# A change to a kernel

A Trainium2 kernel in Tile. Each change is traced through the code before it is run; then its result is given, and at the end why.

## The inputs

From the reference program:

~~~python
D_MODEL = 1024
BATCH = 1
SEQ = 128
DEPTH = 2
DEC_BATCH = 1
DEC_SEQ = 1024
PAST_LEN = 128
GRID_W = 64
HEAD_DIM = 64
N_ATT_HEADS = 4
ATT_WIDTH = N_ATT_HEADS * 2 * HEAD_DIM
N_FOURIER_GROUPS = 4
FOURIER_GROUP_DIM = 64
FOURIER_WIDTH = N_FOURIER_GROUPS * FOURIER_GROUP_DIM
N_GMLP_HEADS = 4
GMLP_HEAD_DIM = 64
GMLP_WIDTH = N_GMLP_HEADS * GMLP_HEAD_DIM
CHUNK = 128
MIX_WIDTH = ATT_WIDTH + FOURIER_WIDTH + GMLP_WIDTH
IN_WIDTH = 4 * ATT_WIDTH + 2 * FOURIER_WIDTH + 3 * GMLP_WIDTH
ROPE_THETA = 10000.0
DEEPNORM_ALPHA = (2.0 * DEPTH) ** 0.25
DEEPNORM_BETA = (8.0 * DEPTH) ** -0.25
LN_EPS = 1e-5
RMS_EPS = 1e-5
BLOCK_Q = 128
kernel_name = 'hybrid_diffattn_fnet_gmlp_flow_step'
_drawn_inputs = setup_inputs
def setup_inputs(seed: int = 0) -> dict:
    key = jax.random.key(seed)
    ks = jax.random.split(key, 20)
    f32 = jnp.float32
    def nrm(k, shape, s):
        return jax.random.normal(k, shape, f32) * s
    return {
        'x_prompt': nrm(ks[0], (BATCH, SEQ, D_MODEL), 1.0),
        'x_sample': nrm(ks[1], (DEC_BATCH, DEC_SEQ, D_MODEL), 1.0),
        'c': nrm(ks[2], (DEC_BATCH, D_MODEL), 1.0),
        'cache_k': nrm(ks[3], (DEC_BATCH, DEPTH, N_ATT_HEADS, PAST_LEN, 2 * HEAD_DIM), 1.0),
        'cache_v': nrm(ks[4], (DEC_BATCH, DEPTH, N_ATT_HEADS, PAST_LEN, 2 * HEAD_DIM), 1.0),
        'c_ctx': nrm(ks[5], (D_MODEL,), 1.0),
        'w_ada': nrm(ks[6], (DEPTH, D_MODEL, 3 * D_MODEL), D_MODEL ** -0.5),
        'b_ada': nrm(ks[7], (DEPTH, 3 * D_MODEL), 0.02),
        'w_in': nrm(ks[8], (DEPTH, D_MODEL, IN_WIDTH), D_MODEL ** -0.5),
        'w_out': nrm(ks[9], (DEPTH, MIX_WIDTH, D_MODEL), DEEPNORM_BETA * MIX_WIDTH ** -0.5),
        'lam_q1': nrm(ks[10], (DEPTH, HEAD_DIM), 0.1),
        'lam_k1': nrm(ks[11], (DEPTH, HEAD_DIM), 0.1),
        'lam_q2': nrm(ks[12], (DEPTH, HEAD_DIM), 0.1),
        'lam_k2': nrm(ks[13], (DEPTH, HEAD_DIM), 0.1),
        'subln_w': 1.0 + nrm(ks[14], (DEPTH, 2 * HEAD_DIM), 0.02),
        'fourier_w': nrm(ks[15], (DEPTH, N_FOURIER_GROUPS, FOURIER_GROUP_DIM, FOURIER_GROUP_DIM), FOURIER_GROUP_DIM ** -0.5),
        'gmlp_ws': nrm(ks[16], (DEPTH, N_GMLP_HEADS, CHUNK, CHUNK), CHUNK ** -0.5),
        'gmlp_bs': nrm(ks[17], (DEPTH, N_GMLP_HEADS, CHUNK), 0.02),
        'ln_g': 1.0 + nrm(ks[18], (DEPTH, D_MODEL), 0.02),
        'ln_b': nrm(ks[19], (DEPTH, D_MODEL), 0.02),
    }
def setup_inputs(seed=0):
    import zlib
    import numpy as np
    out = dict(_drawn_inputs(seed))
    spreads = {}
    factors = {'cache_k': 6.319,
     'cache_v': 5.984,
     'lam_q1': 8.0,
     'lam_k1': 8.0,
     'lam_q2': 5.034,
     'lam_k2': 4.164,
     'subln_w': 8.0,
     'gmlp_bs': 8.0}
    for name, (base, spread) in spreads.items():
        noise = np.random.default_rng([zlib.crc32(name.encode()), seed]).standard_normal(out[name].shape)
        drawn = base * np.exp(spread * noise) if base else spread * noise
        out[name] = __import__('jax').numpy.asarray(drawn.astype(out[name].dtype))
    for name, factor in factors.items():
        out[name] = (out[name] * factor).astype(out[name].dtype)
    return out
~~~

## The kernel

This version passes the check below. Parts that the changes do not touch are left out, as marked.

~~~python
import math
from contextlib import ExitStack
import numpy as np
import concourse.bass as bass
import concourse.tile as tile
from concourse import mybir
from concourse._compat import with_exitstack
F32 = mybir.dt.float32
F32R = mybir.dt.float32r
AF = mybir.ActivationFunctionType
ALU = mybir.AluOpType
AX = mybir.AxisListType
D = 1024
L = 2
H = 4
SEQ_S = 1024
SEQ_P = 128
NT = 9
TOK = 1152
CH = 384
KT = 8
ALPHA = (2.0 * L) ** 0.25
LN_EPS = 1e-5
RMS_EPS = 1e-5
LAM_INIT = [0.8 - 0.6 * math.exp(-0.3 * l) for l in range(L)]
SWAP = [k ^ 16 for k in range(32)]
PACE = 2
SHARE = [0.75, 1.25, 1, 1]
EARLY, LATE = 200, 0
MODS_POOL = (1, 4, 7)
MHEAD = 2
MFILL = 450
TAIL = 4
START_X = (1, 2, 0, 1, 1, 1, 1, 2)
START_W = (0, 0, 1, 2, 0, 0, 0, 0)
H_POOL = ()
AFF = 3
NACT = ()
NEARLY = 6
FILL = [1600, 1500, 1500, 2950]
U_Q, U_K, U_V, U_G, U_F, U_GF, U_U, U_VM, U_GM = 0, 4, 8, 12, 16, 18, 20, 22, 24
X_TAGS = {"wr": ("wraw", "woraw", "wada", "tabr", "mr", "ba"), "z": ("zz", "sh", "gt", "vT", "gmt", "gmg", "fot", "vs", "bd", "pqp", "ws", "kc", "vc", "Pp", "modacc"), "Q": ("Q", "bdr", "wsr", "h32"),
          "sq": ("sq", "wft", "dftp", "msq", "bds", "cb")}
X_BUFS = {"wr": 2, "z": 3, "Q": 2, "sq": 3, "X": 2}
X_TAGS = {n: t for t, names in X_TAGS.items() for n in names}
def f(ap):
    return ap.bitcast(F32)
@with_exitstack
def backbone_step(ctx, tc, xs, xp, cT, w_ada, b_ada, w_in, w_out, ckT, cv, lamv, wf, wsT, bsT,
                  ln_g, ln_b, cst, rope, dft, y_s, y_p, new_k, new_v):
    nc = tc.nc
    pe, dve, act, pool, sp = nc.tensor, nc.vector, nc.scalar, nc.gpsimd, nc.sync
    cp = ctx.enter_context(tc.tile_pool(name="cp", bufs=1))
    hp = ctx.enter_context(tc.tile_pool(name="hp", bufs=1))
    wp = ctx.enter_context(tc.tile_pool(name="wp", bufs=3))
    bp = ctx.enter_context(tc.tile_pool(name="bp", bufs=1))
    st = ctx.enter_context(tc.tile_pool(name="st", bufs=4))
    ps = ctx.enter_context(tc.tile_pool(name="ps", bufs=1, space=bass.MemoryType.PSUM))
    dr = ctx.enter_context(tc.tile_pool(name="dr", bufs=1, space=bass.MemoryType.DRAM))
    def psS(shape=(128, 3, 512), name="S"):
        return ps.tile(list(shape), F32, name=name, tag="S", bufs=2)
    def psM(shape=(128, 512), name="mm"):
        return ps.tile(list(shape), F32, name=name, tag="mm", bufs=2)
    def tW(shape, name="w", dt=F32R):
        return wp.tile(list(shape), dt, name=name, tag="W", bufs=3)
    def tX(shape, name="x", dt=F32):
        tag = X_TAGS.get(name, "X")
        return wp.tile(list(shape), dt, name=name, tag=tag, bufs=X_BUFS[tag])
    def tB(tag, shape, name, dt=F32R):
        return bp.tile(list(shape), dt, name=name, tag=tag, bufs=2)
    def tR(shape=(128, TOK), name="r", dt=F32):
        return bp.tile(list(shape), dt, name=name, tag="R", bufs=3)
    def tP(shape=(128, TOK), name="p", dt=F32):
        return bp.tile(list(shape), dt, name=name, tag="P", bufs=3)
    def tA(shape=(128, 2, NT, 256), name="a", dt=F32R):
        return bp.tile(list(shape), dt, name=name, tag="A", bufs=1)
    def small(shape, name, bufs=3, dt=F32):
        return st.tile(list(shape), dt, name=name, tag=name, bufs=bufs)
    cs = cp.tile([128, 256], F32, name="cs")
    sp.dma_start(cs, cst[:, 0:256])
    ident, onesm = cs[:, 0:128], cs[:, 128:256]
    rp = cp.tile([128, 2, SEQ_S], F32, name="rp")
    epsr = cp.tile([128, 1], F32, name="epsr")
    halfn = cp.tile([128, 1], F32, name="halfn")
    dve.memset(epsr, RMS_EPS)
    dve.memset(halfn, -0.5)
    sel2 = cp.tile([128, 2, 2], F32, name="sel2")
    dve.memset(sel2, 0.0)
    for c in range(2):
        dve.memset(sel2[:, c, c:c + 1], 1.0)
    csil = cp.tile([128, KT, 2], F32, name="csil")
    cb = tX([128, 34], "cb")
    modT = [cp.tile([128, 2, KT, 2], F32, name=f"modT{l}") for l in range(L)]
    gate_d = dr.tile([L, 2, D], F32, name="gate_d")
    x1_d = [dr.tile([128, D], F32, name=f"x1_{t}") for t in range(NT)]
    mix_d = [dr.tile([128, NT, 6, 128], F32, name=f"mix_{l}") for l in range(L)]
    neglam = cp.tile([128, L], F32, name="neglam")
    subs = cp.tile([128, L], F32, name="subs")
    qlo = [cp.tile([128, 2, 128], F32R, name=f"qlo{i}") for i in range(2)]
    qps = [cp.tile([128, 2, 128], F32, name=f"qp{i}") for i in range(2)]
    for t in qlo + qps:
        pool.memset(t if t.dtype == F32 else f(t), 0.0)
    def silu_c():
        sp.dma_start(cb, cT)
        c_in = cb[:, 0:16]
        e = tX([128, KT * 2], "gt")
        t = act.activation(e, c_in, AF.Tanh, scale=0.5)
        with tc.issue_after(t.ins):
            act.preload_act_table_set("natural_log_exp_and_others")
        dve.tensor_scalar(e, e, 0.5, 0.5, op0=ALU.mult, op1=ALU.add)
        c2 = csil.rearrange("p k c -> p (k c)")
        dve.tensor_tensor(c2, c_in, e, op=ALU.mult)
    def small_consts():
        lt = tB("K", [128, 512], "lamt", F32)
        sp.dma_start(lt, lamv.partition_broadcast(128))
        pr = tB("V", [128, 256], "lamp", F32)
        dve.tensor_tensor(pr, lt[:, 0:256], lt[:, 256:512], op=ALU.mult)
        s = tX([128, 4], "gt")
        dve.tensor_reduce(s, pr.rearrange("p (a d) -> p a d", a=4), axis=AX.X, op=ALU.add)
        act.activation(s, s, AF.Exp)
        for l in range(L):
            dve.scalar_tensor_tensor(neglam[:, l:l + 1], s[:, L + l:L + l + 1], -LAM_INIT[l], s[:, l:l + 1],
                                     op0=ALU.add, op1=ALU.subtract)
            dve.tensor_scalar(subs[:, l:l + 1], cb[:, 32 + l:33 + l], -0.5 * (1.0 - LAM_INIT[l]), None, op0=ALU.mult)
    def mods_bias(l, part):
        ba = tX([2, D], "ba")
        sp.dma_start(ba, b_ada[l, part * D:(part + 1) * D].partition_broadcast(2))
        return ba
    def mods_finish(l, part, acc, ba):
        for n in range(2):
            dve.tensor_tensor(ba[:, n * 512:(n + 1) * 512], acc[n], ba[:, n * 512:(n + 1) * 512], op=ALU.add)
        if part == 2:
            sp.dma_start(gate_d[l], ba)
            return
        pt = psM((128, KT, 2), "modt")
        for kt in range(KT):
            pe.transpose(pt[:, kt, :], ba[:, kt * 128:(kt + 1) * 128], ident[0:2, 0:2])
        if part == 1:
            dve.tensor_scalar(modT[l][:, 1], pt, 1.0, None, op0=ALU.add)
        else:
            dve.tensor_copy(modT[l][:, 0], pt)
    def mods(l, part):
        acc = [tX([128, D], "macc") for _ in range(2)]
        for kt in range(KT):
            w = tX([128, D], "wada")
            sp.dma_start(w, w_ada[l, kt * 128:(kt + 1) * 128, part * D:(part + 1) * D])
            for c in range(2):
                k = csil[:, kt, c:c + 1]
                if kt == 0:
                    dve.tensor_scalar(acc[c], w, k, None, op0=ALU.mult)
                elif c == 1 and kt in MODS_POOL:
                    act.activation(w, w, AF.Copy, scale=k)
                    pool.tensor_tensor(acc[c], acc[c], w, op=ALU.add)
                else:
                    dve.scalar_tensor_tensor(acc[c], w, k, acc[c], op0=ALU.mult, op1=ALU.add)
            yield 1000
        ba = mods_bias(l, part)
        mres = psS((2, 2, 512), "mres")
        for n in range(2):
            for c in range(2):
                pe.matmul(mres[:, n], lhsT=sel2[:, c], rhs=acc[c][:, n * 512:(n + 1) * 512], start=c == 0, stop=c == 1)
        mods_finish(l, part, [mres[:, n] for n in range(2)], ba)
        yield 1000
    def norm_stats(src, parts=2):
        bs = small([128, 4, 6], "bns", 2)[:, :parts]
        for i in range(parts):
            dve.bn_stats(bs[:, i], src[:, i * D // parts:(i + 1) * D // parts])
        mv = small([128, 2], "mv")
        dve.bn_aggr(mv, bs)
        rs = small([128, 2], "rs")
        dve.tensor_scalar(rs[:, 0:1], mv[:, 1:2], LN_EPS, None, op0=ALU.add)
        pool.tensor_tensor(rs[:, 1:2], rs[:, 0:1], halfn, op=ALU.pow)
        return mv[:, 0:1], rs[:, 1:2]
    def normalize(dst, src, on_act=False):
        mu, rstd = norm_stats(src)
        if on_act:
            nb = small([128, 1], "nb")
            dve.scalar_tensor_tensor(nb, mu, -1.0, rstd, op0=ALU.mult, op1=ALU.mult)
            act.activation(dst, src, AF.Identity, bias=nb, scale=rstd)
        else:
            dve.tensor_scalar(dst, src, mu, rstd, op0=ALU.subtract, op1=ALU.mult)
    x68 = []
    def load_x0(t):
        if t in (5, 6, 8):
            if t == 6:
                x68.append(tB("K", (128, 2, D), "x0", F32))
            xn = tX((128, D), "x0") if t == 5 else x68[0][:, t // 8]
        else:
            xn = (tR if t % 2 else tP)((128, D), "x0")
        sp.dma_start(xn, xp if t == 8 else xs[t * 128:(t + 1) * 128])
        return xn
    Hc = {}
    def new_h(c):
        Hc[c] = hp.tile([128, 2, KT, CH], F32R, name=f"H{c}", tag=f"H{c}", bufs=1)
    def make_h(l, t, xn):
        cnd = 1 if t == 8 else 0
        c, o = t // 3, (t % 3) * 128
        for half in range(2):
# ... lines 199 to 213 left out
            pool.tensor_tensor(lo, h32, f(hi), op=ALU.subtract)
    def make_h_pair(l, c, kp, xs3, h32):
        if c == 1 and kp % 2 == 0:
            pts = [psM((128, CH), "xt") for _ in range(2)]
# ... lines 218 to 236 left out
    def start(proj):
        raw = [hp.tile([128, 3, KT, 256], F32, name="wa", tag=f"H{c}", bufs=1) for c in (1, 2)]
# ... lines 239 to 244 left out
        def project(q):
            for kt in (2 * q, 2 * q + 1):
                for i in range(3):
                    for n, (a, b) in enumerate(((0, 0), (0, 1), (1, 0))):
                        pe.matmul(z[:, i, :CH], lhsT=proj.w[i][:, a, kt, :], rhs=Hc[0][:, b, kt, :],
                                  start=kt == 0 and n == 0, stop=kt == KT - 1 and n == 2)
# ... lines 251 to 297 left out
        for kp in range(4):
            make_h_pair(0, 2, kp, xn[6:9], h2[:, kp % 2])
    def load_unit(l, u, hi, lo, eng=pool, name="wraw"):
        raw = tX([128, KT, 128], name)
        sp.dma_start(raw, w_in[l, u].rearrange("p (k m) -> p k m", k=KT))
        act.activation(hi, raw, AF.Copy)
        eng.tensor_tensor(lo, raw, f(hi), op=ALU.subtract)
    def load_w128(l, u, name="wraw"):
        w = tW([128, 2, KT, 128], "w128")
        load_unit(l, u, w[:, 0], w[:, 1], name=name)
        return w
    def load_w256(l, u):
        whi, wlo = tW([128, KT, 256], "whi"), tW([128, KT, 256], "wlo")
        for j in range(2):
            load_unit(l, u + j, whi[:, :, j * 128:(j + 1) * 128], wlo[:, :, j * 128:(j + 1) * 128], dve if j else pool)
        return whi, wlo
    def mm_dims(w, c, late=None):
        z = psM((128, CH), "z")
        n = 0
        for kt in range(KT):
            for a, b in ((0, 0), (0, 1), (1, 0)):
                pe.matmul(z, lhsT=w[:, a, kt, :], rhs=Hc[c][:, b, kt, :], start=n == 0, stop=n == 23)
                n += 1
            if kt == 3 and late:
                late()
            yield 486
        return z
    def mm_tok(w, ts):
        z = psM((128, len(ts), 256), "zt")
        for i, t in enumerate(ts):
            c, o = t // 3, (t % 3) * 128
            n = 0
            for kt in range(KT):
                for a in range(2):
                    pe.matmul(z[:, i, :], lhsT=Hc[c][:, a, kt, o:o + 128],
                              rhs=w[0][:, kt, :], start=n == 0, stop=False)
                    n += 1
                yield 218
            for kt in range(KT):
                pe.matmul(z[:, i, :], lhsT=Hc[c][:, 0, kt, o:o + 128],
                          rhs=w[1][:, kt, :], start=False, stop=kt == KT - 1)
                if kt % 2:
                    yield 218
        return z
    def silu_to(dst, z, tmp):
        act.activation(tmp, z, AF.Exp, scale=-1.0)
        act.activation(tmp, tmp, AF.Ln, bias=1.0)
        act.activation(tmp, tmp, AF.Exp, scale=-1.0)
        dve.tensor_tensor(dst, z, tmp, op=ALU.mult)
    def rotate(z, c, scale, dst, prompt):
        n = CH if c < 2 else 256
        zz = tX([128, CH], "zz")
        sh = tX([128, CH], "sh")
        act.activation(zz, z, AF.Copy, scale=scale)
# ... lines 352 to 361 left out
    def split_k(K, sl, src):
        for m, a, b in ((0, 0, 64), (1, 64, 0)):
            act.activation(K[a:a + 64, m, sl], src[a:a + 64], AF.Copy)
            pool.tensor_tensor(K[b:b + 64, m, sl], src[a:a + 64], f(K[a:a + 64, m, sl]), op=ALU.subtract)
    res = {}
    class KUnit:
        def __init__(self, l, h):
            self.u = (l, U_K + h)
            self.l, self.h = l, h
        def begin(self):
            K = self.K = tB("K", [128, 2, TOK], "K")
            kp = self.kp = small([128, 128], "kp", 2)
            kc = tX([128, 128], "kc")
            sp.dma_start(kc, ckT[self.l, self.h])
            split_k(K, slice(SEQ_S, TOK), kc)
            res["k", self.l, self.h] = K, kp
        def chunk(self, c, z):
            r = rotate(z, c, 1.0, None, [(self.kp, slice(0, 128))])
            split_k(self.K, slice(c * CH, c * CH + r.shape[1]), r)
            if c == 2:
                sp.dma_start(new_k[self.l, self.h], self.kp)
    class QUnit:
        def __init__(self, l, h):
            self.u = (l, U_Q + h)
            self.key = ("q", l, h)
        def begin(self):
            self.r, self.p = tR(name="qr"), qps[self.key[2] % 2]
            res[self.key] = self.r, self.p
        def chunk(self, c, z):
            halves = [slice(64 * m, 64 * m + 64) for m in range(2)]
            rotate(z, c, 0.125, self.r, [(self.p[r, m], r) for m, r in enumerate(halves)])
    class VUnit:
        def __init__(self, l, h):
            self.u = (l, U_V + h)
            self.l, self.h = l, h
        def begin(self):
            V = self.V = tB("V", [128, 2, NT, 128], "V")
            self.vp = small([128, 128], "vp", 2)
            vc = tX([128, 128], "vc")
            sp.dma_start(vc, cv[self.l, self.h])
            act.activation(V[:, 0, 8], vc, AF.Copy)
            pool.tensor_tensor(V[:, 1, 8], vc, f(V[:, 0, 8]), op=ALU.subtract)
            res["v", self.l, self.h] = V, self.vp
        def chunk(self, c, z):
            vT = tX([128, CH], "vT")
            act.activation(vT, z, AF.Copy)
            return lambda: self.turn(c, vT)
        def turn(self, c, vT):
            V = self.V
            pt = psM((128, 3, 128), "vt")
            for j in range(3):
                pe.transpose(pt[:, j], vT[:, j * 128:(j + 1) * 128], ident)
            n = 3 if c < 2 else 2
            sl = slice(3 * c, 3 * c + n)
            act.activation(V[:, 0, sl], pt[:, :n], AF.Copy)
            if c == 2:
                act.activation(self.vp, pt[:, 2], AF.Copy)
                sp.dma_start(new_v[self.l, self.h], self.vp)
            dve.tensor_tensor(V[:, 1, sl], pt[:, :n], f(V[:, 0, sl]), op=ALU.subtract)
    class GUnit:
        def __init__(self, l, u, key):
            self.u = (l, u)
            self.key = key
        def begin(self):
            self.gs = res[self.key] = tR(name="gs")
        def chunk(self, c, z):
            silu_to(self.gs[:, c * CH:(c + 1) * CH], z, tX([128, CH], "gt"))
    finished = set()
    class Units:
        def __init__(self, units):
            self.units, self.w, self.loaded = units, {}, 0
        def load_to(self, i, name="wraw"):
            while self.loaded <= min(i, len(self.units) - 1):
                self.w[self.loaded] = load_w128(*self.units[self.loaded].u, name)
                self.loaded += 1
        def gen(self, which, together=False, chunks=(0, 1, 2)):
            late = None
            for g in ([which] if together else [[i] for i in which]):
                self.load_to(g[-1])
                if chunks[0] == 0:
                    for i in g:
                        self.units[i].begin()
                for c in chunks:
                    for i in g:
                        z = yield from mm_dims(self.w[i], c, late)
                        with tc.high_priority(offset=LATE):
                            late = self.units[i].chunk(c, z)
                        if c == chunks[0] and i == g[0]:
                            self.load_to(g[-1] + 1)
                        yield 0
                for i in g if chunks[-1] == 2 else ():
                    del self.w[i]
                    finished.add(self.units[i].u)
            if late:
                late()
    class Stream:
        def __init__(self, *gens):
            self.gens, self.debt = list(gens), 0.0
        def fill(self, ns):
            self.debt += ns
            while self.gens and self.debt > 0:
                try:
                    self.debt -= next(self.gens[0])
                except StopIteration:
                    self.gens.pop(0)
            if not self.gens:
                self.debt = 0.0
        def until(self, *units):
            while self.gens and not finished.issuperset(units):
                self.debt = 0.0
                self.fill(1)
        def drain(self):
            self.fill(float("inf"))
            self.debt = 0.0
    def softmax_diff(l, p1, p2, zz, name):
        rz = small([128, 2], "rz")
        dve.reciprocal(rz, zz)
        pool.tensor_scalar(p2, p2, rz[:, 1:2], neglam[:, l:l + 1], op0=ALU.mult, op1=ALU.mult)
        return dve.scalar_tensor_tensor(p1, p1, rz[:, 0:1], p2, op0=ALU.mult, op1=ALU.add)
    def square_o(o, n):
        sq = tX([128, 256], "sq")
        act.activation(sq[:, :n], o, AF.Square)
        return sq
    def finish_o(l, o, ms, sq, n, gs, sl):
        pe.matmul(ms, lhsT=onesm, rhs=sq[:, :n], start=True, stop=True)
        dve.scalar_tensor_tensor(gs[:, sl], o, subs[:, l:l + 1], gs[:, sl], op0=ALU.mult, op1=ALU.mult)
        m = tX([128, 256], "msq")[:, :n]
        act.activation(m, ms, AF.Identity, bias=epsr)
        act.activation(sq[:, :n], m, AF.Ln)
        act.activation(sq[:, :n], sq[:, :n], AF.Exp, scale=-0.5)
        pool.tensor_tensor(m, m, sq[:, :n], op=ALU.mult)
        pool.tensor_tensor(m, m, sq[:, :n], op=ALU.mult)
        pool.tensor_tensor(gs[:, sl], gs[:, sl], sq[:, :n], op=ALU.mult)
        dve.scalar_tensor_tensor(gs[:, sl], m, 3.0, gs[:, sl], op0=ALU.subtract, op1=ALU.mult)
    class Head:
        def __init__(self, l, h):
            self.l, self.h = l, h
            (self.K, self.kp), (self.qr, self.qp) = (res.pop((n, l, h)) for n in "kq")
        def begin_values(self):
            (self.V, self.vp), self.gs = (res.pop((n, self.l, self.h)) for n in "vg")
        def pack(self, p):
            qr, qs = self.qr, slice(p * 256, p * 256 + 256)
            Q = self.Q = tX([128, 2, 256], "Q", F32R)
            act.activation(Q[0:64, 0], qr[0:64, qs], AF.Copy)
            act.activation(Q[64:128, 0], qr[0:64, qs], AF.Copy)
            act.activation(Q[64:128, 1], qr[64:128, qs], AF.Copy)
            act.activation(Q[0:64, 1], qr[64:128, qs], AF.Copy)
            return Q
        def low(self, i, Q):
            ql = slice((i % 2) * 128, (i % 2) * 128 + 128)
            for m in range(2):
                r = slice(64 * m, 64 * m + 64)
                pool.tensor_tensor(qlo[i % 2][r, m], self.qr[r, i * 128:(i + 1) * 128], f(Q[r, m, ql]), op=ALU.subtract)
        def score(self, Q, i, m, zz):
            S, K = psS(), self.K
            ql = slice((i % 2) * 128, (i % 2) * 128 + 128)
            for e, q in enumerate((Q[:, m, ql], qlo[i % 2][:, m])):
                for n in range(3):
                    pe.matmul(S[:, n, :CH], lhsT=q, rhs=K[:, m, n * CH:(n + 1) * CH], start=e == 0, stop=e == 1)
            nm = small([128, 1], "nm", 4)
            dve.tensor_reduce(nm, S[:, :, :CH], axis=AX.XY, op=ALU.max, negate=True)
            P = tP(name="P")
            act.activation(P.rearrange("p (c k) -> p c k", c=3), S[:, :, :CH], AF.Exp, bias=nm,
                           accum_out=zz[:, m:m + 1])
            return P
        def transpose(self, i, a):
            if i % 2 == 0:
                self.A = tA()
            T = psS((128, 3, 4, 128), "T")
            ql = slice((i % 2) * 128, (i % 2) * 128 + 128)
            for kt in range(NT):
                pe.transpose(T[:, kt // 3, kt % 3, :], a[:, kt * 128:(kt + 1) * 128], ident)
            hi = self.A[:, 0, :, ql].rearrange("p (c k) q -> p c k q", c=3)
            lo = self.A[:, 1, :, ql].rearrange("p (c k) q -> p c k q", c=3)
            act.activation(hi, T[:, :, 0:3], AF.Copy)
            dve.tensor_tensor(lo, T[:, :, 0:3], f(hi), op=ALU.subtract)
        def values(self, p):
            pv = psS((128, 2, 256), "pv")
            for kt in range(NT):
                for e, (a, b) in enumerate(((0, 0), (0, 1), (1, 0))):
                    pe.matmul(pv[:, 0, :], lhsT=self.V[:, a, kt, :], rhs=self.A[:, b, kt, :],
                              start=kt == 0 and e == 0, stop=kt == 8 and e == 2)
            sq = square_o(pv[:, 0], 256)
            return lambda: finish_o(self.l, pv[:, 0], pv[:, 1], sq, 256, self.gs, slice(p * 256, (p + 1) * 256))
        def store(self):
            sp.dma_start(mix_d[self.l][:, :, self.h, :], self.gs.rearrange("p (t k) -> p t k", t=NT))
        def prompt(self):
            l = self.l
            nm = small([128, 2], "nmp", 2)
            zz = small([128, 2], "zzp", 2)
            P = tX([128, 2, 128], "Pp")
            for m in range(2):
                S = psM((128, 128), "sp")
                pe.matmul(S, lhsT=self.qp[:, m], rhs=self.kp, start=True, stop=True)
                dve.tensor_reduce(nm[:, m:m + 1], S, axis=AX.X, op=ALU.max, negate=True)
                act.activation(P[:, m], S, AF.Exp, bias=nm[:, m:m + 1], accum_out=zz[:, m:m + 1])
                yield 0.5 * PACE
            softmax_diff(l, P[:, 0], P[:, 1], zz, "p")
            yield 0.5 * PACE
            pt = psM((128, 128), "atp")
            pe.transpose(pt, P[:, 0], ident)
            aT = P[:, 1]
            act.activation(aT, pt, AF.Copy)
            yield 0.5 * PACE
            pv = psM((128, 2, 128), "pvp")
            pe.matmul(pv[:, 0], lhsT=self.vp, rhs=aT, start=True, stop=True)
            sq = square_o(pv[:, 0], 128)
            yield 0.5 * PACE
            finish_o(l, pv[:, 0], pv[:, 1], sq, 128, self.gs, slice(SEQ_S, TOK))
    def attention(l, fill):
        hd = Qn = None
        turn = None
        done = None
        side = Stream()
        for n in range(8 * H + 2):
            h, i = min(n // 8, H - 1), n % 8
            if n < 8 * H:
                if i == 0:
                    fill.until((l, U_K + h), (l, U_Q + h), (l, U_V + h))
                    hd = Head(l, h)
                    Qn = hd.pack(0)
                    hd.low(0, Qn)
                if i % 2 == 0:
                    Q = Qn
                zz = small([128, 2], "zz2", 4)
                with tc.high_priority(offset=EARLY):
                    p1 = hd.score(Q, i, 0, zz)
                if i < 7:
                    hd.low(i + 1, Qn)
                with tc.high_priority(offset=EARLY):
                    side.fill(1)
                yield h, 0
                with tc.high_priority(offset=EARLY):
                    p2 = hd.score(Q, i, 1, zz)
                if i % 2 == 0 and i < 6:
                    Qn = hd.pack(i // 2 + 1)
                with tc.high_priority(offset=EARLY):
                    side.fill(1)
                yield h, 1
            if done:
                if done[1] == 0:
                    fill.until((l, U_G + done[0].h))
                    done[0].begin_values()
                with tc.high_priority(offset=EARLY):
                    finish = done[0].values(done[1])
                with tc.high_priority(offset=EARLY):
                    side.fill(1)
                yield h, 2
                with tc.high_priority(offset=EARLY):
                    finish()
                if done[1] == 0:
                    side.gens.append(done[0].prompt())
                if done[1] == 3:
                    with tc.high_priority(offset=EARLY):
                        side.drain()
                    done[0].store()
                done = None
            if turn:
# ... lines 620 to 623 left out
                    done = th, ti // 2
                turn = None
                with tc.high_priority(offset=EARLY):
                    side.fill(1)
                yield h, 3
            if n < 8 * H:
                with tc.high_priority(offset=EARLY):
                    softmax_diff(l, p1, p2, zz, "s")
                turn = hd, i, p1
    TG = [[0, 1], [2, 3], [4, 5], [6, 7], [8]]
    def local_u(l):
        ug = res["u", l] = tB("V", [128, NT, 256], "ug", F32)
        w = load_w256(l, U_U)
        for ts in TG:
            z = yield from mm_tok(w, ts)
            act.activation(ug[:, ts[0]:ts[-1] + 1], z, AF.Copy)
        w = load_w256(l, U_GM)
        for ts in TG:
            z = yield from mm_tok(w, ts)
            t = tX([128, 2, 256], "gmt")[:, :len(ts)]
            g = tX([128, 2, 256], "gmg")[:, :len(ts)]
            silu_to(g, z, t)
            sl = ug[:, ts[0]:ts[-1] + 1]
            pool.tensor_tensor(sl, sl, g, op=ALU.mult)
    def local_vm(l):
        vm = res["vm", l] = tB("K", [128, NT, 256], "vm", F32)
        w = load_w256(l, U_VM)
        for ts in TG:
            z = yield from mm_tok(w, ts)
            n = len(ts) * H
            v = vm[:, ts[0]:ts[-1] + 1]
            act.activation(v, z, AF.Copy)
            mv = small([128, 2 * H, 2], "mvv", 2)
            rs = small([128, 2 * H], "rsv", 2)
            for i in range(n):
                b6 = small([128, 6], "b6", 4)
                dve.bn_stats(b6, v[:, i // H, (i % H) * 64:(i % H) * 64 + 64])
                dve.bn_aggr(mv[:, i], b6)
            dve.tensor_scalar(rs[:, :n], mv[:, :n, 1], LN_EPS, None, op0=ALU.add)
            pool.tensor_tensor(rs[:, :n], rs[:, :n], halfn.to_broadcast([128, n]), op=ALU.pow)
            yield 0
            for i in range(n):
                sl = v[:, i // H, (i % H) * 64:(i % H) * 64 + 64]
                dve.tensor_scalar(sl, sl, mv[:, i, 0:1], rs[:, i:i + 1], op0=ALU.subtract, op1=ALU.mult)
    def local_f(l):
        ff = [tX((128, 4, 256), "ff") for _ in range(2)]
        fp = [small([128, 128], n, 2) for n in ("vp", "kp")]
        res["f", l] = ff, fp
        w = load_w256(l, U_F)
        for ts in TG:
            z = yield from mm_tok(w, ts)
            t = ts[0] % 4
            if ts[0] == 8:
                for j in range(2):
                    act.activation(fp[j], z[:, 0, j * 128:(j + 1) * 128], AF.Copy)
            else:
                act.activation(ff[ts[0] // 4][:, t:t + 2], z, AF.Copy)
    def local_gmlp(l):
        ug, vm = (res.pop((n, l)) for n in ("u", "vm"))
        bs = small([128, H], "bs", 1)
        sp.dma_start(bs, bsT[l])
        vr = tA((128, 2, NT, 256), "vr")
        for j in range(2):
            cj = slice(j * 128, (j + 1) * 128)
            ws = tX([128, 2, 128], "ws")
            sp.dma_start(ws, wsT[l, :, 2 * j:2 * j + 2])
            wsr = tX([128, 2, 2, 128], "wsr", F32R)
            split(wsr[:, 0], wsr[:, 1], ws)
            split(vr[:, 0, :, cj], vr[:, 1, :, cj], vm[:, :, cj], dve if j else pool)
            mg = tP((128, NT, 128), "mg")
            for hh in range(2):
                h = 2 * j + hh
                ch = slice(h * 64, (h + 1) * 64)
                for t0, t1 in ((0, 5), (5, 9)):
                    s = psS((128, t1 - t0, 64), "sg")
                    for n, (a, b) in enumerate(((0, 0), (0, 1), (1, 0))):
                        pe.matmul(s, lhsT=wsr[:, a, hh, :], rhs=vr[:, b, t0:t1, ch], start=n == 0, stop=n == 2)
                    dve.scalar_tensor_tensor(mg[:, t0:t1, hh * 64:(hh + 1) * 64], s, bs[:, h:h + 1],
                                             ug[:, t0:t1, ch], op0=ALU.add, op1=ALU.mult)
                    yield 400
            mt = tP((128, NT, 128), "mt")
            pt = psS((128, 3, 4, 128), "mtt")
            for t in range(NT):
                pe.transpose(pt[:, t // 3, t % 3], mg[:, t], ident)
            act.activation(mt.rearrange("p (a t) k -> p a t k", a=3), pt[:, :, 0:3], AF.Copy)
            sp.dma_start(mix_d[l][:, :, 4 + j, :], mt)
            yield 1000
    def split(hi, lo, src, eng=None):
        act.activation(hi, src, AF.Copy)
        (eng or pool).tensor_tensor(lo, src, f(hi), op=ALU.subtract)
    def fourier_weights(l, j):
        wt = tX([128, 64], "wft")
        sp.dma_start(wt, wf[l, j])
        bd = tX([128, 2, 128], "bd")
        pool.memset(bd, 0.0)
        pw = psS((128, 2, 64), "pw")
        bds = tX([128, 2, 128], "bds")
        sp.dma_start(bds, cst[:, 256:512].rearrange("p (q k) -> p q k", q=2))
        for q in range(2):
            pe.matmul(pw[:, q], lhsT=bds[:, q], rhs=wt, start=True, stop=True)
        for g in range(2):
            r = slice(64 * g, 64 * g + 64)
            dve.tensor_copy(bd[r, :, 64 * g:64 * g + 64], pw[r])
        bdr = tX([128, 2, 2, 128], "bdr", F32R)
        split(bdr[:, 0], bdr[:, 1], bd)
        return bdr
    def fourier_tables(l, eo, tab):
        for hf in range(2):
            raw = tX((128, 2, 512), "tabr")
            sp.dma_start(raw, dft[eo, hf].rearrange("p (a n) -> p a n", a=2))
            sl = slice(2 * hf, 2 * hf + 2)
            split(tab[0][:, sl], tab[1][:, sl], raw, dve if hf else pool)
    PASSES = ((0, 0), (0, 1), (1, 0))
    def fourier_prepare(l):
        ff, fp = res.pop(("f", l))
        tab = {1: (tB("K", [128, 4, 512], "tabk"), tB("V", [128, 4, 512], "tabv"))}
        fourier_tables(l, 1, tab[1])
        yield 0
        fo, bdr = [], []
        for j in range(2):
            cj = slice(j * 128, (j + 1) * 128)
            w = tW((128, 4, 4, 128), "fo")
            fo.append(w)
            for eo, op in ((1, ALU.subtract), (0, ALU.add)):
                t = tX((128, 4, 128), "fot")
                dve.tensor_tensor(t, ff[0][:, :, cj], ff[1][:, :, cj], op=op)
                split(w[:, 2 * eo], w[:, 2 * eo + 1], t, pool if eo else dve)
            yield 0
        for j in range(2):
            bdr.append(fourier_weights(l, j))
            yield 0
        ta = tA((128, 2, 4, 512), "taba")
        tab[0] = ta[:, 0], ta[:, 1]
        fourier_tables(l, 0, tab[0])
        res["four", l] = fo, bdr, tab, fp
        yield 0
    def local_fourier(l):
        gsf = [res.pop(("gf", l, j)) for j in range(2)]
        fo, bdr, tab, fp = res.pop(("four", l))
        dftp = tX((128, 256), "dftp")
        sp.dma_start(dftp, cst[:, 512:768])
        for j in range(2):
            cj = slice(j * 128, (j + 1) * 128)
            w, bd = fo[j], bdr[j]
            PQ = tW((128, 2, 2, 2, 256), "PQ")
            F = res["F", l, j] = tR(name="F")
# ... lines 770 to 803 left out
            U = uv[:, 0].rearrange("p (e k) -> p e k", e=2)
# ... lines 805 to 812 left out
    def load_w_out(l):
        wo = {}
        def load(kt, hi, lo):
            raw = tX((128, D), "woraw")
            sp.dma_start(raw, w_out[l, kt * 128:(kt + 1) * 128, :])
            split(hi, lo, raw, dve if kt in (1, 2, 3) else pool)
            wo[kt] = hi, lo
# ... lines 820 to 822 left out
        h2 = hp.tile([128, 6, D], F32R, name="wo2", tag="H2", bufs=1)
# ... lines 824 to 829 left out
    MIX = (0, 1, 2, 3, 6, 7, 4, 5)
    def load_mix(l, t, first=False):
        mr = tX((128, 6, 128), "mr0" if first else "mr")
        sp.dma_start(mr, mix_d[l][:, t])
        mx = hp.tile([128, 2, KT, 128], F32R, name="mx0", tag="H1", bufs=1) if first else tW((128, 2, KT, 128), "mx")
        split(mx[:, 0, 0:6], mx[:, 1, 0:6], mr, dve if t == 8 else pool)
        return mx
    def out_proj(l, wo, mx):
        gate = tR((128, D), "gate")
        ln = tB("K", [128, 2, D], "ln", F32)
        lng, lnb = ln[:, 0], ln[:, 1]
        sp.dma_start(gate, gate_d[l, 0:1, :].partition_broadcast(128))
        sp.dma_start(lng, ln_g[l:l + 1].partition_broadcast(128))
        sp.dma_start(lnb, ln_b[l:l + 1].partition_broadcast(128))
        F = [res.pop(("F", l, j)) for j in range(2)]
        for t in (0, 1, 2, 3, 4, 5, 8, 6, 7):
# ... lines 846 to 855 left out
            for n in range(nc_):
                z = psM((128, w), "y")
                ns = slice(n * w, (n + 1) * w)
                i = 0
                for k, kt in enumerate(MIX):
                    for a, b in PASSES:
                        pe.matmul(z, lhsT=mx[:, a, k, :], rhs=wo[kt][b][:, ns], start=i == 0, stop=i == 23)
                        i += 1
                dve.tensor_tensor(r[:, ns], z, gate[:, ns], op=ALU.mult)
# ... lines 865 to 868 left out
            if last:
                mu, rstd = norm_stats(r, nc_)
                for ns in (slice(0, 512), slice(512, D)):
                    dve.scalar_tensor_tensor(r[:, ns], r[:, ns], mu, lng[:, ns], op0=ALU.subtract, op1=ALU.mult)
                for ns in (slice(0, 512), slice(512, D)):
                    dve.scalar_tensor_tensor(r[:, ns], r[:, ns], rstd, lnb[:, ns], op0=ALU.mult, op1=ALU.add)
                    sp.dma_start(y_s[t * 128:(t + 1) * 128, ns], r[:, ns])
                continue
            normalize(r, r, on_act=True)
            pool.tensor_tensor(r, r, lng, op=ALU.mult)
            dve.tensor_tensor(r, r, lnb, op=ALU.add)
            if l + 1 < L:
                sp.dma_start(x1_d[t], r)
                normalize(x, r, on_act=True)
                if t // 3 not in Hc:
                    new_h(t // 3)
                make_h(l + 1, t, x)
            else:
                sp.dma_start(y_p if t == 8 else y_s[t * 128:(t + 1) * 128], r)
    def projection(l):
        units = []
        for h in range(H):
            units += [KUnit(l, h), VUnit(l, h), QUnit(l, h), GUnit(l, U_G + h, ("g", l, h))]
        return Units(units)
    silu_c()
    proj = projection(0)
    start(proj)
    for l in range(L):
        if l:
            proj = projection(l)
        fill = Stream(proj.gen(range(0, 3), together=True, chunks=(0, 1, 2) if l else (2,)), proj.gen(range(3, 4 * H)),
                      local_vm(l), local_u(l), local_f(l))
        extra = [mods(l, 2)] + ([mods(l + 1, 0), mods(l + 1, 1)] if l + 1 < L else [])
        extra = Stream(*extra)
        with tc.manual_schedule(engines={mybir.EngineType.PE}):
            for n, (h, step) in enumerate(attention(l, fill)):
                fill.fill(FILL[h] * SHARE[step])
                if h >= MHEAD:
                    extra.fill(MFILL)
        extra.drain()
        fill.drain()
        post = Stream(local_gmlp(l), fourier_prepare(l))
        fill.gens.append(Units([GUnit(l, U_GF + j, ("gf", l, j)) for j in range(2)]).gen(range(2)))
        fill.fill(1000)
        while fill.gens:
            post.fill(700)
            fill.fill(1500)
        post.drain()
        Hc.clear()
        Stream(local_fourier(l)).drain()
        out_proj(l, load_w_out(l), load_mix(l, 0, first=True))
def _constants():
    g = np.arange
    cst = np.zeros((128, 768), np.float32)
    cst[:, 0:128] = np.eye(128)
    cst[:, 128:256] = 1.0 / 128
    a = 2 * np.pi * (np.outer(g(64), g(64)) % 64) / 64
    for i in range(2):
        s = slice(64 * i, 64 * i + 64)
        cst[s, 256 + 64 * i:320 + 64 * i] = np.cos(a)
        cst[s, 384 + 64 * i:448 + 64 * i] = -np.sin(a)
    a = 2 * np.pi * (np.outer(g(128), g(128)) % 128) / 128
    cst[:, 512:640] = np.cos(a) / math.sqrt(128 * 64)
    cst[:, 640:768] = np.sin(a) / math.sqrt(128 * 64)
    inv = (np.float32(10000.0) ** (-g(16, dtype=np.float32) / np.float32(16))).astype(np.float32)
    tok = g(SEQ_S)
    rope = np.zeros((128, 2, SEQ_S), np.float32)
    for p in range(128):
        ax, half, fr = (p % 64) // 32, (p % 32) // 16, p % 16
# ... lines 938 to 952 left out
def kernel(**inputs):
# ... lines 954 to 977 left out
    }
    outs = {"y_s": (SEQ_S, D), "y_p": (SEQ_P, D), "new_k": (L, H, 128, SEQ_P), "new_v": (L, H, SEQ_P, 128)}
    arrays = {f"in_{k}_dram": np.ascontiguousarray(v) for k, v in arrays.items()}
    nc = bacc.Bacc("TRN2", target_bir_lowering=False, num_devices=1, dynamic_dma_scratch_size=1024)
    args = [nc.dram_tensor(k, v.shape, mybir.dt.from_np(v.dtype), kind="ExternalInput").ap()
            for k, v in arrays.items()]
    args += [nc.dram_tensor(f"out_{k}_dram", s, F32, kind="ExternalOutput").ap() for k, s in outs.items()]
# ... lines 985 to 990 left out
~~~

## The check

Each version is built for the chip and then run in the instruction-level simulator with its race detector on. The run must end, and the outputs must be finite and agree with the reference within bounds. A version can fail by a data race, a semaphore race, a deadlock, NaN or inf, wrong values, a read of memory that it has not written, or a refusal by the build. The simulator fills memory that was never written with NaN and refuses most reads of bytes that still belong to an earlier tile. Tile gives a tile its slot at its first write; tiles of one tag take their slots in the order in which the code first writes them, while other ready work may be reordered; a deadlock over slots is found when the kernel is built.

## Change 1, to the kernel above

~~~diff
--- before.py
+++ after.py
@@ -28,8 +28,8 @@
 SHARE = [0.75, 1.25, 1, 1]
 EARLY, LATE = 200, 0
 MODS_POOL = (1, 4, 7)
-MHEAD = 2
-MFILL = 450
+MHEADS = (0, 1)
+MFILL = 480
 TAIL = 4
 START_X = (1, 2, 0, 1, 1, 1, 1, 2)
 START_W = (0, 0, 1, 2, 0, 0, 0, 0)
@@ -37,9 +37,9 @@
 AFF = 3
 NACT = ()
 NEARLY = 6
-FILL = [1600, 1500, 1500, 2950]
+FILL = [2450, 2450, 1600, 1700]
 U_Q, U_K, U_V, U_G, U_F, U_GF, U_U, U_VM, U_GM = 0, 4, 8, 12, 16, 18, 20, 22, 24
-X_TAGS = {"wr": ("wraw", "woraw", "wada", "tabr", "mr", "ba"), "z": ("zz", "sh", "gt", "vT", "gmt", "gmg", "fot", "vs", "bd", "pqp", "ws", "kc", "vc", "Pp", "modacc"), "Q": ("Q", "bdr", "wsr", "h32"),
+X_TAGS = {"wr": ("wraw", "woraw", "wada", "tabr", "mr", "ba"), "z": ("zz", "sh", "gt", "vT", "gmt", "gmg", "fot", "vs", "bd", "pqp", "ws", "kc", "vc", "Pp", "modacc", "vg", "fg"), "Q": ("Q", "bdr", "wsr", "h32"),
           "sq": ("sq", "wft", "dftp", "msq", "bds", "cb")}
 X_BUFS = {"wr": 2, "z": 3, "Q": 2, "sq": 3, "X": 2}
 X_TAGS = {n: t for t, names in X_TAGS.items() for n in names}
@@ -93,6 +93,8 @@
     modT = [cp.tile([128, 2, KT, 2], F32, name=f"modT{l}") for l in range(L)]
     gate_d = dr.tile([L, 2, D], F32, name="gate_d")
     x1_d = [dr.tile([128, D], F32, name=f"x1_{t}") for t in range(NT)]
+    f_d = [dr.tile([128, NT, 256], F32, name=f"f_{l}") for l in range(L)]
+    vm_d = [dr.tile([128, NT, 256], F32, name=f"vm_{l}") for l in range(L)]
     mix_d = [dr.tile([128, NT, 6, 128], F32, name=f"mix_{l}") for l in range(L)]
     neglam = cp.tile([128, L], F32, name="neglam")
     subs = cp.tile([128, L], F32, name="subs")
@@ -434,7 +436,7 @@
             while self.loaded <= min(i, len(self.units) - 1):
                 self.w[self.loaded] = load_w128(*self.units[self.loaded].u, name)
                 self.loaded += 1
-        def gen(self, which, together=False, chunks=(0, 1, 2)):
+        def gen(self, which, together=False, chunks=(0, 1, 2), ahead=99):
             late = None
             for g in ([which] if together else [[i] for i in which]):
                 self.load_to(g[-1])
@@ -447,7 +449,7 @@
                         with tc.high_priority(offset=LATE):
                             late = self.units[i].chunk(c, z)
                         if c == chunks[0] and i == g[0]:
-                            self.load_to(g[-1] + 1)
+                            self.load_to(min(g[-1] + 1, ahead))
                         yield 0
                 for i in g if chunks[-1] == 2 else ():
                     del self.w[i]
@@ -563,11 +565,11 @@
             aT = P[:, 1]
             act.activation(aT, pt, AF.Copy)
             yield 0.5 * PACE
-            pv = psM((128, 2, 128), "pvp")
-            pe.matmul(pv[:, 0], lhsT=self.vp, rhs=aT, start=True, stop=True)
-            sq = square_o(pv[:, 0], 128)
+            pv = psM((128, 128), "pvp")
+            pe.matmul(pv, lhsT=self.vp, rhs=aT, start=True, stop=True)
+            sq = square_o(pv, 128)
             yield 0.5 * PACE
-            finish_o(l, pv[:, 0], pv[:, 1], sq, 128, self.gs, slice(SEQ_S, TOK))
+            finish_o(l, pv, psM((128, 128), "msp"), sq, 128, self.gs, slice(SEQ_S, TOK))
     def attention(l, fill):
         hd = Qn = None
         turn = None
@@ -645,13 +647,13 @@
             silu_to(g, z, t)
             sl = ug[:, ts[0]:ts[-1] + 1]
             pool.tensor_tensor(sl, sl, g, op=ALU.mult)
-    def local_vm(l):
-        vm = res["vm", l] = tB("K", [128, NT, 256], "vm", F32)
+    def local_vm(l, then):
         w = load_w256(l, U_VM)
+        then()
         for ts in TG:
             z = yield from mm_tok(w, ts)
             n = len(ts) * H
-            v = vm[:, ts[0]:ts[-1] + 1]
+            v = tX([128, 2, 256], "vg")[:, :len(ts)]
             act.activation(v, z, AF.Copy)
             mv = small([128, 2 * H, 2], "mvv", 2)
             rs = small([128, 2 * H], "rsv", 2)
@@ -665,19 +667,27 @@
             for i in range(n):
                 sl = v[:, i // H, (i % H) * 64:(i % H) * 64 + 64]
                 dve.tensor_scalar(sl, sl, mv[:, i, 0:1], rs[:, i:i + 1], op0=ALU.subtract, op1=ALU.mult)
-    def local_f(l):
+            sp.dma_start(vm_d[l][:, ts[0]:ts[-1] + 1], v)
+    def load_vm(l):
+        vm = res["vm", l] = tB("K", [128, NT, 256], "vm", F32)
+        sp.dma_start(vm, vm_d[l])
+        yield 0
+    def load_f(l):
         ff = [tX((128, 4, 256), "ff") for _ in range(2)]
         fp = [small([128, 128], n, 2) for n in ("vp", "kp")]
+        for i in range(2):
+            sp.dma_start(ff[i], f_d[l][:, 4 * i:4 * i + 4])
+            sp.dma_start(fp[i], f_d[l][:, 8, i * 128:(i + 1) * 128])
         res["f", l] = ff, fp
+        yield 0
+    def local_f(l, then):
         w = load_w256(l, U_F)
+        then()
         for ts in TG:
             z = yield from mm_tok(w, ts)
-            t = ts[0] % 4
-            if ts[0] == 8:
-                for j in range(2):
-                    act.activation(fp[j], z[:, 0, j * 128:(j + 1) * 128], AF.Copy)
-            else:
-                act.activation(ff[ts[0] // 4][:, t:t + 2], z, AF.Copy)
+            fg = tX([128, 2, 256], "fg")[:, :len(ts)]
+            act.activation(fg, z, AF.Copy)
+            sp.dma_start(f_d[l][:, ts[0]:ts[-1] + 1], fg)
     def local_gmlp(l):
         ug, vm = (res.pop((n, l)) for n in ("u", "vm"))
         bs = small([128, H], "bs", 1)
@@ -896,15 +906,19 @@
     for l in range(L):
         if l:
             proj = projection(l)
-        fill = Stream(proj.gen(range(0, 3), together=True, chunks=(0, 1, 2) if l else (2,)), proj.gen(range(3, 4 * H)),
-                      local_vm(l), local_u(l), local_f(l))
+        fill = Stream(proj.gen(range(0, 3), together=True, chunks=(0, 1, 2) if l else (2,)),
+                      proj.gen(range(3, 7), ahead=6), local_f(l, lambda: proj.load_to(7)),
+                      proj.gen(range(7, 11), ahead=10), local_vm(l, lambda: proj.load_to(11)),
+                      proj.gen(range(11, 4 * H)), load_vm(l), load_f(l), local_u(l))
         extra = [mods(l, 2)] + ([mods(l + 1, 0), mods(l + 1, 1)] if l + 1 < L else [])
         extra = Stream(*extra)
         with tc.manual_schedule(engines={mybir.EngineType.PE}):
             for n, (h, step) in enumerate(attention(l, fill)):
                 fill.fill(FILL[h] * SHARE[step])
-                if h >= MHEAD:
+                if h in MHEADS:
                     extra.fill(MFILL)
+                else:
+                    extra.drain()
         extra.drain()
         fill.drain()
         post = Stream(local_gmlp(l), fourier_prepare(l))
~~~

### Trace

1. Hunks in order.
- Constants: `MHEAD` becomes `MHEADS = (0, 1)`, `MFILL` 480, `FILL` [2450, 2450, 1600, 1700]. "vg" and "fg" join tag z (3 slots).
- New DRAM tiles `f_d`, `vm_d`, [128, 9, 256] per layer.
- `gen` gets `ahead`, which caps the prefetch into tag W (3 slots).
- `prompt`: "pvp" is split into "pvp" and "msp", both tag mm (2 slots).
- `local_vm`: stages through "vg" into `vm_d` and calls `then()`. `load_vm` reloads into tag K.
- `load_f`: reloads "ff" (tag X, 2 slots) and `fp` (tags vp, kp). `local_f` stages through "fg" into `f_d`.
- Driver: new fill order. `extra` runs in heads 0 and 1 and is drained from head 2.

2. Space and operands. "fg" and "vg" are 2×256×4 = 2048 bytes, equal to "gmt" already in z, so no slot grows. "msp" stays within one mm bank. The new DMAs are F32 to F32 on `sp`, with no cast and no PSUM side. `local_f` writes `f_d[l]` over tiles 0–1 up to 8, and `load_f` is traced later in the same stream, so all nine tiles are written before the read. The same holds for `vm_d`.

3. Tag W at unit 6. With `ahead=6`, only w6 is live when `gen(range(3, 7))` ends. `load_w256` takes two slots for whi and wlo. `then()` loads w7 into the third slot once w6 is released, which needs only unit 6's matmuls, traced earlier. w8 is loaded after unit 7's first chunk, after all `mm_tok` matmuls. Units 10 and 11 repeat this. W closes.

4. Work available per generator. A unit yields 3×8×486 = 11664. `local_f` yields 9×(8×218 + 4×218) = 23544. Each n-step makes one fill at steps 0 and 1, step 2 only when `done`, and step 3 when `turn`. Steps 0, 1 and 3 sum to 0.75 + 1.25 + 1 = 3.0, and step 2 adds 1.0 about every second trip. The lines that set `done` are partly left out (620–623). The printed `done = th, ti // 2` suggests a pair completes on odd `ti`.

5. Head 0, n = 0..7. Shares: 8×2 + 7 (turn, n = 1..7) + 2 or 3 (done, set at n = 2, 4, 6 and used at n = 3, 5, 7) = 26, which gives 63700. At n = 3 `fill.until(G0)` finds 3 trips' worth, about 10 shares or 24500, already beyond G0's 11664. Needed before head 1: G0, K1, V1, Q1 = 46656. The remaining 17044 goes into `local_f`, so it is mid-run at n = 8.

6. Tag K and V during head 0. K1 and V1 take the second slot of each tag. K2 is unit 8 and needs K0's slot. Cumulative work before unit 8 begins: 46656 + 23544 + 11664 (G1) = 81864. That is 18164 past n = 8, about 7.4 shares, so around n = 9 or 10. K0's last read is the score at n = 7, so K2 is safe.

7. Does V2 arrive before V0 is released? V2 (unit 9) begins at 93528, which is 29828 past 63700, or 12.2 shares. V0's last read is `values(3)`: turn i = 7 at n = 8 sets `done`, and it runs at n = 9. Shares: n = 8 gives 3, n = 9 gives 4, n = 10 gives 3, so V2 begins near n = 11. Clear by two trips.

8. Tag R (3 slots). qr0, gs0 and qr1 (unit 6) fill it during head 0. G1 (unit 7) begins at 70200, which is 6500 past n = 8, or 2.65 shares. n = 8 step 0 adds 1837, step 1 reaches 4900, step 3 reaches 7350. So gs1 is first written late in n = 8. qr0's last reads are `pack(3)` at n = 4 and `low(7)` at n = 6, so its slot is free. Q2 (unit 10) begins at 105192, 16.9 shares past n = 8, near n = 12. The live tiles are qr1 and gs1, and gs0 was stored at n = 9. R holds.

9. Head 1 total. n = 8..15 has 24 + 4 = 28 shares, or 68600, cumulative 132300. Q2 ends at 116856, and `local_vm` runs to 140400. It is 15444 in at n = 16. `qps[0]` is rewritten by Q2's chunk 2 near n = 14, and head 0's `prompt` ended at n = 5.

10. Head 2 at 1600. 28 shares give 44800, cumulative 177100. `local_vm` ends at 140400, 5 shares in, at n = 17 step 1. G2 then begins while qr2 and gs1 are live; qr1 was last read at n = 14, so a slot is free. K3 begins at 152064 (n = 19), V3 at 163728 (n = 21), Q3 at 175392 (n = 23). `until` finishes Q3 at n = 24. R then holds gs2 and qr3, with qr2 last read at n = 22 and gs1 stored at n = 17.

11. Head 3 at 1700, with debt reset. G3 takes 11664, or 6.9 shares, ending near n = 25 step 3. `load_vm` then takes K2's slot, last read at n = 23. `load_f` takes kp and vp slots of head 2, whose prompt was drained at n = 25 at the latest. Both follow at once because they yield 0.

12. Does "ug" find a V slot? `local_u` writes it after the first `mm_tok` group, near n = 26 or 27. V2's last read is `values(3)` at n = 25, traced before the step-2 yield. Free.

13. Tag X. "macc" and "ff" share 2 slots. `extra` is drained at the first yield with h = 2 (n = 16), so every "macc" is released well before `load_f`. The old order, which kept "ff" after the mods, is preserved.

14. Tag z with long-lived tiles. "vg" is held across a `yield 0`, which leaves debt unchanged, so `fill` continues without a break. "fg" is released by its DMA immediately. "Pp" (one slot) and a pending "vT" can coexist. "vT" is consumed by `late()` at kt == 3, before the next unit's rotate takes zz and sh. With Pp, zz and sh the count is 3.

15. Tag mm in `prompt`. "pvp" is live across a yield, and a fill `z` may be mid-accumulation, so two slots are held. Then `finish_o` issues `pe.matmul(ms, ...)` into "msp", a third mm tile. It must wait for a release. pvp's last reader is `dve.scalar_tensor_tensor(gs[:, sl], o, ...)`, which depends on pv, `subs` and `gs`, not on `ms`. `manual_schedule` fixes PE only, and other ready work may be reordered, so DVE can release pvp first. The later readers of `ms` run on ACT. One exposure remains: a fill `z` can finish and a new one be first written between pvp and msp. That new tile can take the old `z`'s slot, released by its ACT or DVE evacuation, which does not depend on msp. No cycle forms. pv and ms are two tiles, so ACT and DVE never share a bank while both are live.

16. Weighing. No unwritten read, illegal operand or space growth was found. The slot timings of steps 6–12 have margin. The tightest is "ug" near n = 26, traced after the release. The riskiest new access is the "msp" matmul under fixed PE order, which the DVE read of `o` in `finish_o` closes. A slot deadlock at build is the leading residual risk, since the counts lean on the omitted attention lines. The version is expected to pass.

Verdict before the run: it passes the check (chance of passing: 66 in 100).

### Result

The version passed the check. It also gave the right result on a Trainium2 chip.

## Why change 1 passed

A near version deadlocked:

~~~text
DeadlockException: Deadlock detected!
Tile bs_12471 (needed by I-12472, InstDMACopy from kernel.py::694) is waiting for a slot of tag 'bs' (without tag= or offset=, a tile's tag is its name) of pool 'st' (bufs=1); all of that tag's slots are held by bs_5774.
Tile ff_4780 (needed by I-4784, InstDMACopy from kernel.py::679) is waiting for a slot of tag 'X' of pool 'wp' (bufs=2); all of that tag's slots are held by macc_2542, macc_2543.
Tile vt_2827 (needed by I-2828, InstMatmult from kernel.py::415) is waiting for a slot of tag 'mm' of pool 'ps' (bufs=2); all of that tag's slots are held by pvp_2814, z_2792.
[cut]
~~~

From that version to this one:

~~~diff
--- before.py
+++ after.py
@@ -61,5 +61,5 @@
         return ps.tile(list(shape), F32, name=name, tag="S", bufs=2)
     def psM(shape=(128, 512), name="mm"):
-        t_=ps.tile(list(shape), F32, name=name, tag="mm", bufs=2); print("MM",t_.tensor.name if hasattr(t_,"tensor") else t_); return t_
+        return ps.tile(list(shape), F32, name=name, tag="mm", bufs=2)
     def tW(shape, name="w", dt=F32R):
         return wp.tile(list(shape), dt, name=name, tag="W", bufs=3)
@@ -566,9 +566,9 @@
             act.activation(aT, pt, AF.Copy)
             yield 0.5 * PACE
-            pv = psM((128, 2, 128), "pvp")
-            pe.matmul(pv[:, 0], lhsT=self.vp, rhs=aT, start=True, stop=True)
-            sq = square_o(pv[:, 0], 128)
+            pv = psM((128, 128), "pvp")
+            pe.matmul(pv, lhsT=self.vp, rhs=aT, start=True, stop=True)
+            sq = square_o(pv, 128)
             yield 0.5 * PACE
-            finish_o(l, pv[:, 0], pv[:, 1], sq, 128, self.gs, slice(SEQ_S, TOK))
+            finish_o(l, pv, psM((128, 128), "msp"), sq, 128, self.gs, slice(SEQ_S, TOK))
     def attention(l, fill):
         hd = Qn = None
~~~

The weakest place is tag "mm" (`bufs=2`). With the new stream order and the new `FILL`, a V unit's deferred `turn` falls inside the prompt head. `mm_dims` calls `late()` at `kt == 3`, so "vt" is first written while that unit stream's `z` is half accumulated and holds one slot. The other slot must come free without any later PE instruction, because `manual_schedule` fixes PE order.

The near version broke this rule. Its message has `vt_2827` waiting on slots held by `pvp_2814, z_2792`. There "pvp" also held `pv[:, 1]`, written by `pe.matmul(ms, lhsT=onesm, ...)`, which stands behind the transposes in PE order. By the trace's counts, head 1's "pvp" is written at n = 13 step 0. The fill after it runs from 105350 to about 107187 and reaches `late()` in Q2's first chunk at 105192 + 3×486 = 106650, and `finish_o` follows at step 1. `z` also finishes behind them. Tile found the cycle at build, so no program resulted. The `bs` and `X` waits are likely downstream.

With `psM((128, 128), "msp")`, PE touches "pvp" once. Its release needs only ACT's Square and the DVE read of `o`, whose operands `subs` and `gs` do not depend on `ms`.

The joint "pvp" also stands in the original kernel. Its pacing likely kept `turn` out of the yield between `square_o` and `finish_o`; no run isolates this. The rule comes from the code and the message.

The trace in hindsight. Step 15 decided it: "pvp" is released by a DVE read that does not depend on `ms`. It tested "msp" and a new `z` as the third "mm" tile, but missed "vt", the tile the near version names.

Step 5's "about 10 shares or 24500" holds: n = 0 gives 2 shares, n = 1 and 2 give 3 each, and steps 0 and 1 of n = 3 add 2 before `fill.until` runs. Step 8's "gs1 is first written late in n = 8" is false: that is only the tile() call in `begin`. The first write follows chunk 0's matmuls, at 6500 + 8×486 = 10388, about 4.2 shares, in n = 9 step 1, and qr0's slot is free by then too. Step 7's "near n = 11" holds: 3+4+3 = 10 shares, then n = 11 passes 12.2.

Steps 4–12 rested on the left-out `done` lines. The pass settles the slot-deadlock doubt of step 16.

To carry over. When pacing or stream order changes under a fixed PE order, list every tile of a two-slot PSUM tag that can be first written while both slots are held, deferred callbacks such as `late()` included. Check that one holder's release needs no later PE instruction.
